# A change to a kernel

A Trainium2 kernel in raw Bass. Each change is traced through the code before it is run; then its result is given, and at the end why.

## The inputs

From the reference program:

~~~python
D_MODEL = 1024
BATCH = 1
SEQ = 256
DEPTH = 1
DEC_BATCH = 8
DEC_SEQ = 8
PAST_LEN = 2048
PAGE_SIZE = 128
MIX_WIDTH = D_MODEL
RET_WIDTH = MIX_WIDTH // 2
RET_HEADS = 4
RET_HEAD_DIM = RET_WIDTH // RET_HEADS
MLSTM_WIDTH = MIX_WIDTH - RET_WIDTH
MLSTM_HEADS = 4
MLSTM_HEAD_DIM = MLSTM_WIDTH // MLSTM_HEADS
CONV_WIDTH = 4
CHUNK = 128
ROPE_BASE = 10000.0
N_EXPERTS = 32
TOP_K = 4
D_FF = D_MODEL
SWIGLU_LIMIT = 7.0
SWIGLU_ALPHA = 1.702
EXPERT_BLOCK = 128
N_MOD = 6
EPS = 1e-6
PROJ_SIZES = (RET_WIDTH, RET_WIDTH, RET_WIDTH, RET_WIDTH, 2 * MLSTM_WIDTH, MLSTM_WIDTH, MLSTM_WIDTH, MLSTM_HEADS, MLSTM_HEADS)
PROJ_COLS = sum(PROJ_SIZES)
kernel_name = 'hybrid_retention_mlstm_moe_step'
_drawn_inputs = setup_inputs
def setup_inputs(seed: int = 0) -> dict:
    key = jax.random.key(seed)
    ks = iter(jax.random.split(key, 32))
    f32 = jnp.float32
    def nrm(shape, scale):
        return jax.random.normal(next(ks), shape, f32) * scale
    return {
        'x_prompt': nrm((BATCH, SEQ, D_MODEL), 1.0),
        'x_sample': nrm((DEC_BATCH, DEC_SEQ, D_MODEL), 1.0),
        'c_prompt': nrm((BATCH, D_MODEL), 1.0),
        'c_sample': nrm((DEC_BATCH, D_MODEL), 1.0),
        'state_ret': nrm((DEPTH, DEC_BATCH, RET_HEADS, RET_HEAD_DIM, RET_HEAD_DIM), 0.5),
        'state_mlstm_c': nrm((DEPTH, DEC_BATCH, MLSTM_HEADS, MLSTM_HEAD_DIM, MLSTM_HEAD_DIM), 0.5),
        'state_mlstm_n': nrm((DEPTH, DEC_BATCH, MLSTM_HEADS, MLSTM_HEAD_DIM), 0.5),
        'state_mlstm_m': nrm((DEPTH, DEC_BATCH, MLSTM_HEADS), 1.0),
        'state_conv': nrm((DEPTH, DEC_BATCH, CONV_WIDTH - 1, 2 * MLSTM_WIDTH), 1.0),
        'w_mod': nrm((DEPTH, D_MODEL, N_MOD * D_MODEL), 0.5 * D_MODEL ** -0.5),
        'b_mod': nrm((DEPTH, N_MOD * D_MODEL), 0.02),
        'g_mix': 1.0 + nrm((DEPTH, D_MODEL), 0.02),
        'g_ffn': 1.0 + nrm((DEPTH, D_MODEL), 0.02),
        'w_in': nrm((DEPTH, D_MODEL, PROJ_COLS), D_MODEL ** -0.5),
        'b_igate': nrm((DEPTH, MLSTM_HEADS), 0.1),
        'b_fgate': jnp.linspace(3.0, 6.0, MLSTM_HEADS, dtype=f32)[None, :] + nrm((DEPTH, MLSTM_HEADS), 0.1),
        'w_conv': nrm((DEPTH, CONV_WIDTH, 2 * MLSTM_WIDTH), CONV_WIDTH ** -0.5),
        'b_conv': nrm((DEPTH, 2 * MLSTM_WIDTH), 0.02),
        'g_ret': 1.0 + nrm((DEPTH, RET_HEADS, RET_HEAD_DIM), 0.02),
        'g_mlstm': 1.0 + nrm((DEPTH, MLSTM_HEADS, MLSTM_HEAD_DIM), 0.02),
        'w_out': nrm((DEPTH, MIX_WIDTH, D_MODEL), MIX_WIDTH ** -0.5),
        'w_router': nrm((DEPTH, D_MODEL, N_EXPERTS), D_MODEL ** -0.5),
        'b_router': nrm((DEPTH, N_EXPERTS), 0.01),
        'w_up': nrm((DEPTH, N_EXPERTS, D_MODEL, 2 * D_FF), D_MODEL ** -0.5),
        'b_up': nrm((DEPTH, N_EXPERTS, 2 * D_FF), 0.02),
        'w_down': nrm((DEPTH, N_EXPERTS, D_FF, D_MODEL), D_FF ** -0.5),
        'b_down': nrm((DEPTH, N_EXPERTS, D_MODEL), 0.02),
        'g_final': 1.0 + nrm((D_MODEL,), 0.02),
    }
def setup_inputs(seed=0):
    import zlib
    import numpy as np
    out = dict(_drawn_inputs(seed))
    spreads = {}
    factors = {'g_ffn': 3.414,
     'g_ret': 7.69,
     'g_mlstm': 8.0,
     'b_router': 5.831,
     'b_up': 8.0,
     'b_down': 33.583,
     'g_final': 9.349}
    for name, (base, spread) in spreads.items():
        noise = np.random.default_rng([zlib.crc32(name.encode()), seed]).standard_normal(out[name].shape)
        drawn = base * np.exp(spread * noise) if base else spread * noise
        out[name] = __import__('jax').numpy.asarray(drawn.astype(out[name].dtype))
    for name, factor in factors.items():
        out[name] = (out[name] * factor).astype(out[name].dtype)
    return out
~~~

## The kernel

This version passes the check below. Parts that the changes do not touch are left out, as marked.

~~~python
import numpy as np
import concourse.bass as bass
from concourse import mybir
from contextlib import ExitStack
D = 1024
KD = D // 128
SEQ, NSEQ, TS = 256, 8, 8
NTOK = SEQ + NSEQ * TS
NT = 3
ROWS = [128, 128, 64]
H = 4
HD = 128
# ... lines 13 to 19 left out
ROUNDS = -(-NTOK // BIG_BLOCK)
# ... lines 21 to 23 left out
def constant_tables():
# ... lines 25 to 27 left out
    t["ident"] = np.eye(128, dtype=f)
    t["ones"] = np.ones((128, 128), f)
    low = i[None, :] <= i[:, None]
    same = (i[:, None] // TS) == (i[None, :] // TS)
# ... lines 32 to 35 left out
    t["maskS"] = sm[:, :64].copy()
    t["maskST"] = np.ascontiguousarray(sm.T)[:, :64].copy()
    t["triS"] = (low & same).T.astype(f)[:, :64].copy()
# ... lines 39 to 43 left out
    pos = np.stack([i, i + 128, PAST + i % TS], 1).astype(f)
# ... lines 45 to 48 left out
    idx = np.stack([i, i, i % TS], 1).astype(f)
    length = np.array([128, 128, TS], f)
    t["qdec"] = np.exp(lg * (idx[:, :, None] + 1)).astype(f).reshape(128, NT * H)
    t["kdec"] = (np.exp(lg * (length[None, :, None] - 1 - idx[:, :, None])) * f(SCALE)).astype(f).reshape(128, NT * H)
    t["seqmask"] = ((i[:, None] // TS) == np.arange(NSEQ)[None, :]).astype(f)
    t["quadmask"] = ((i[:, None] // TS) % 4 == np.arange(4)[None, :]).astype(f)
# ... lines 55 to 59 left out
def gate_selectors():
    s = np.zeros((128, 4, NTOK), np.float32)
    cond = np.concatenate([np.zeros(SEQ, int), 1 + np.arange(NSEQ * TS) // TS])
    for t in range(4):
        s[32 * t + cond, t, np.arange(NTOK)] = 1
    return s.reshape(128, 4 * NTOK)
def build(nc, a):
# ... lines 67 to 72 left out
    with ctx:
        WORDS = 53200
        mem = ctx.enter_context(nc.sbuf_tensor("mem", [128, WORDS], F32))
        psum = ctx.enter_context(nc.psum_tensor("psum", [128, 8, 512], F32))
        def at(off, *shape):
            n = int(np.prod(shape))
            assert off + n <= WORDS, (off, shape)
            v = mem[:, off:off + n]
            if len(shape) == 1:
                return v
            names = "abcd"[:len(shape)]
            return v.rearrange(f"p ({' '.join(names)}) -> p {' '.join(names)}",
                               **{k: s for k, s in zip(names, shape)})
# ... lines 86 to 111 left out
        ident = K("ident")
# ... lines 113 to 125 left out
        m0all = at(take(32), NSEQ, H)
# ... lines 127 to 135 left out
        gate = at(take(NT * 33), NT, 33)
# ... lines 137 to 156 left out
        hT = at(o, KD, NTOK)
        comb = at(o + 1280, 2, H, HD + 1)
        xg = at(o, KD, 128)
        Pg = at(o + 1024, NT, 128); G = at(o + 1408, NTOK)
        o += KD * NTOK
        modr = at(o, 12, 128)
        yd = at(o, 2, 512)
        gateA_p = at(o, D); gateA_s = at(o + D, 512)
# ... lines 165 to 171 stand in the diff
        brow_late = at(o + 1024, 512); modr_late = at(o, 4, 128); nrm = at(o + 512, H, 128); o += 1536
        gateF_p = at(o, D); gateF_s = at(o + D, D)
        xpp = at(o, KD, 3 + SEQ); xps = at(o + KD * (3 + SEQ), KD, NSEQ, 3 + TS)
        o += KD * (3 + SEQ) + KD * NSEQ * (3 + TS)
        o5 = o
        qkT = at(o, KD, NTOK); o += KD * NTOK
        rT = at(o, KD, NTOK); xnT = rT; o += KD * NTOK
        x2 = at(o5, NT, D)
        lgT = at(o5 + 6144, NTOK)
        bias = at(o5 + 3072, 768)
# ... lines 182 to 188 stand in the diff
        vaug = at(o, NT, H, HD + 1); o += NT * H * (HD + 1)
        Wm = at(o, NT, H, 128); o += 1536
        tmpA = at(o, H, 128); wg = at(o, KD, 32); o += 512
        assert o <= WORDS, o
        o = 4 * SLOT
        S0_near = at(o, 2, NSEQ, HD + 1); brow = at(o, 512)
        o += 2 * NSEQ * (HD + 1)
        QM = at(o, 2, NSEQ, 72); QMF = at(o, 2, 576); o += 1152
        vmask0 = at(o, 2, 4, HD); convrow = at(o, D); lgTm = at(o, NTOK); o += 1024
# ... lines 198 to 203 left out
        mlS = at(o, H, NSEQ); o += 32
# ... lines 205 to 207 left out
        def S0(i):
            return S0_near[:, i] if i < 2 else at(2 * SLOT + (i - 2) * NSEQ * (HD + 1), NSEQ, HD + 1)
        SMALL, STORES = 7, 6
        LAST_ORDER = (2, 0, 1)
# ... lines 212 to 219 left out
        def S(name):
            if name not in sems:
                sems[name] = ctx.enter_context(nc.semaphore(name))
            return sems[name]
# ... lines 224 to 254 left out
        def flat(bank0, n):
            return psum[:, bank0:bank0 + -(-n // 512), :].rearrange("p b n -> p (b n)")[:, 0:n]
        def rows_of(t):
            return flat(2 if t < 2 else 6, D)
# ... lines 259 to 301 left out
        def tok(t):
            return slice(128 * t, 128 * t + ROWS[t])
        block = ctx.enter_context(nc.Block())
        @block.sync
        def _(sp):
            sp.dma_start(crow[0:1, :], a["c_prompt"]).then_inc(S("c_in"), 16)
            sp.dma_start(crow[1:9, :], a["c_sample"]).then_inc(S("c_in"), 16)
            sp.dma_start(ident, a["tables"][:, 0:128]).then_inc(S("tables_in"), 16)
# ... lines 310 to 313 left out
            for n in range(NCH):
# ... lines 315 to 318 left out
                if n == 14:
# ... lines 320 to 322 left out
                    rows = a["gate_rows"].rearrange("r (n u c) -> r n u c", n=4, u=4)
                    for u in range(4):
                        sp.dma_start(rows[:, :, u, :], gst[32 * u:32 * u + 32]).then_inc(S("gates_out"), 16)
                    sp.wait_ge(S("gates_out"), 16 * 4)
                    sp.dma_start(gateF_p, a["gate_rows"][0:1, D:2 * D].to_broadcast([128, D])).then_inc(S("gates_in"), 16)
                    sp.dma_start(gateA_p, a["gate_rows"][0:1, 0:D].to_broadcast([128, D])).then_inc(S("gates_in"), 16)
                    sp.dma_start(gateF_s[0:64, :], a["gate_rows"][1:1 + NSEQ, D:2 * D].unsqueeze(1).to_broadcast([NSEQ, TS, D]))                        .then_inc(S("gates_in"), 16)
# ... lines 330 to 332 left out
                if n == 6:
                    sp.dma_start(at(C0 + 128, CW - 128), a["tables"][:, 128:CW]).then_inc(S("more_tables_in"), 16)
                    selectors = a["selectors"].rearrange("p (u t) -> p u t", u=4)
                    sp.dma_start(selS, selectors[:, :, SEQ:NTOK]).then_inc(S("sel_in"), 16)
# ... lines 337 to 342 left out
                    sp.dma_start(m0tok[0:NSEQ * TS, :], a["state_mlstm_m"][0].unsqueeze(1).to_broadcast([NSEQ, TS, H]))\
# ... lines 344 to 361 left out
            def load_last(its):
                for i, c in enumerate(DOWN_ORDER):
                    sp.wait_ge(piece_done[i // 2], its)
# ... lines 365 to 392 left out
            def store_rows():
                for i, t in enumerate(LAST_ORDER):
# ... lines 395 to 397 left out
                    sp.dma_start(dst, x2[0:ROWS[t], t, :]).then_inc(S("y_out"), 16)
# ... lines 399 to 413 left out
        def _(pe):
# ... lines 415 to 449 left out
            def mod_transposed(n):
# ... lines 451 to 453 left out
                pe.transpose(psum[:, q % BANKS, 0:128], modr[:, n, :], ident).then_inc(S("projected"), 1)
# ... lines 455 to 517 left out
            pe.transpose(psum[:, q % BANKS, 0:32], nrow[0:32, :], ident[0:32, 0:32]).then_inc(S("projected"), 1)
# ... lines 519 to 664 left out
            def state_sample(i):
# ... lines 666 to 674 left out
                for u in range(2):
                    rows = slice(32 * u, 32 * u + 32)
# ... lines 677 to 715 left out
            def out_product(t, u, ks=range(KD)):
# ... lines 717 to 720 left out
                for k in ks:
# ... lines 722 to 725 left out
                    for v in range(2):
                        last = pe.matmul(psum[64 * v:64 * v + 64, 6 + u, 0:256], hT[:, k, tok(t)],
# ... lines 728 to 730 left out
            def turn_normed(t):
# ... lines 732 to 735 left out
                for k in range(KD):
                    last = pe.transpose(flat(0, D)[:, 128 * k:128 * k + n], yfin[0:n, t, 128 * k:128 * k + 128],
                                        ident[0:n, 0:n])
                last.then_inc(S("xn2_turned"), 1)
            def route_tile(t):
# ... lines 741 to 743 left out
                for k in range(KD):
                    g = k % 4
                    last = pe.matmul(psum[32 * g:32 * g + 32, 4, tok(t)], wr[:, k, :], hT[:, k, tok(t)],
                                     start=(k < 4), stop=(k >= 4))
                last.then_inc(S("routerT"), 1)
            def turn_logits(t):
# ... lines 750 to 753 left out
                pe.matmul(psum[0:n, 5, 32 * t:32 * t + 32], lgT[:, tok(t)], K("fold"), start=True, stop=True)\
                    .then_inc(S("logits"), 1)
            def turn_rows(t):
# ... lines 757 to 762 left out
                for k in range(KD):
                    last = pe.transpose(rows_of(t)[0:ROWS[t], 128 * k:128 * k + 128], hT[:, k, tok(t)], ident)
# ... lines 765 to 792 left out
            pe.transpose(psum[0:32, 2, 0:128], nT[:, 1, :], ident)
            pe.transpose(psum[0:4, 2, 128:256], Cst[:, 1, :, HD], ident).then_inc(S("n_rows"), 1)
            pe.wait_ge(S("late_copied"), 4)
            for j in range(4):
                last = pe.transpose(psum[:, 3, 128 * j:128 * j + 128], modr_late[:, j, :], ident)
# ... lines 798 to 828 left out
            def gather_first():
# ... lines 830 to 834 left out
                for part in range(3):
                    for t in range(NT):
                        pe.wait_ge(S(f"part{part}"), t + 1)
                        for k in range(KD):
                            last = pe.matmul(psum[:, 4 + k // 4, 128 * (k % 4):128 * (k % 4) + 128],
                                             h2p[:, part, t, dealt(k)], P[:, t, :],
                                             start=False, stop=(part == 2 and t == NT - 1 and k % 4 == 3))
                last.then_inc(S("gathered"), 1)
            def gather(i, count, turned, e=None):
                def products(slots):
                    pe.wait_ge(S("P_ready"), i + 1)
                    for k in range(KD):
                        for part in range(3):
                            for t in range(NT):
                                last = pe.matmul(psum[:, 4 + k // 4, 128 * (k % 4):128 * (k % 4) + slots],
                                                 h2p[:, part, t, dealt(k)], P[:, t, 0:slots],
                                                 start=(part == 0 and t == 0), stop=(part == 2 and t == NT - 1))
# ... lines 852 to 865 left out
            def up_products(slots, weights):
                if slots in (32, 96):
                    w = weights.rearrange("p (l n) -> p l n", l=2)
                    return [(psum[32 * q:32 * q + 32, g, :], slice(32 * g, 32 * g + 32), w[:, :, 256 * q:256 * q + 256])
                            for g in range(slots // 32) for q in range(4)]
                if slots == 64:
                    return [(psum[64 * q:64 * q + 64, lin, :], slice(0, 64),
                             weights[:, D * lin + 512 * q:D * lin + 512 * q + 512])
                            for lin in range(2) for q in range(2)]
                return [(psum[:, b, :], slice(0, 128), weights[:, 512 * b:512 * b + 512]) for b in range(4)]
# ... lines 876 to 889 left out
            def turn_activations(it, slots):
                pe.wait_ge(S("act_ready"), it + 1)
                for j in range(KD * slots // 128):
                    last = pe.transpose(flat(4, D)[:, 128 * j:128 * j + 128],
                                        gt_.rearrange("p u (w i h) -> p u w h i", w=2, h=2)[:, j // 4, j // 2 % 2, j % 2, :],
                                        ident)
                last.then_inc(S("act_turned"), 1)
            def down(it, slots, end=False, acts=actT):
                first = 4 if end else 6
                def place(c, *shape):
                    return last_slot(DOWN_ORDER.index(c), *shape) if end else down_slot(c, *shape)
                home = 0 if end else UP
# ... lines 902 to 905 left out
                for u in range(2):
                    pe.matmul(psum[0:slots, first + u, :], bsel_down[:, 0:slots],
                              bparts[:, 2 * D + 512 * u:2 * D + 512 * u + 512], start=True, stop=False)
                last = [None] * DOWN
                for j in range(pieces):
                    for u in range(2):
                        for q in range(tiles):
# ... lines 913 to 919 left out
                            if last[c] is None:
                                if end:
                                    pe.wait_ge(S(f"last{c}_in"), 16)
                                else:
                                    pe.wait_ge(piece_in[UP + c], 16 * (it + 2))
                            last[c] = pe.matmul(psum[slots * q:slots * q + slots, first + u, :], turned,
                                                place(c, 2, D)[:, piece % 2, 512 * u:512 * u + 512],
                                                start=(j == 0 and q > 0), stop=(j == pieces - 1))
# ... lines 928 to 936 stand in the diff
                for t in range(NT):
                    rows = ROWS[t]
                    last = pe.transpose(psum[:, bank, tok(t)], Pg[0:rows, t, :], ident[0:rows, 0:rows])
                last.then_inc(S("Pg_turned"), 1)
            def expert(e):
                with pe.If(e >= BEHIND):
                    by_size(pe, count_two_back(e), lambda slots: down(e - 2, slots))
                with pe.Else():
# ... lines 945 to 950 left out
                with pe.If(e >= BEHIND):
                    pe.wait_ge(S("y_copied"), e + 1)
# ... lines 953 to 969 left out
            def expert_later(r, e, it, count_before):
# ... lines 971 to 973 left out
                pe.wait_ge(S("y_copied"), it + 1)
                pe.wait_ge(S("gate_ready"), it + 1)
                pe.wait_ge(S("lin_clipped"), it + 1)
                scatter(it, 0)
                scatter(it, 1)
                pe.wait_ge(S("xg_ready"), ig + 2)
                turn_activations(it, SIZES[3])
                pe.wait_ge(S("added"), 3 * it + 1 + CLEARED)
                turn_weights(it, 2)
                scatter(it, 2)
                by_size(pe, count_before, lambda slots: down(it - 1, slots))
# ... lines 985 to 1015 stand in the diff
            gather_first()
            pe.wait_ge(S("counts_ready"), 1)
            def count_two_back(e):
                return pe.value_load(counts_shifted[0:1, bass.ds(e, 1)], min_val=0, max_val=NTOK)
            def count_at(i):
                where = slice(i, i + 1) if isinstance(i, int) else bass.ds(i, 1)
                return pe.value_load(counts_i[0:1, where], min_val=0, max_val=NTOK)
            with pe.Fori(0, NE) as e:
                expert(e)
            by_size(pe, count_at(NE - 1), lambda slots: down(NE - 2, slots))
            most = pe.value_load(counts_i[0:1, NE + 2:NE + 3], min_val=0, max_val=NTOK)
# ... lines 1027 to 1036 left out
        def _(act):
# ... lines 1038 to 1050 left out
            def evac(name, pairs):
                act.wait_ge(S("projected"), Q[name] + 1)
                for dst, src in pairs[:-1]:
                    act.copy(dst, src)
                act.copy(*pairs[-1]).then_inc(S("evacuated"), 1)
# ... lines 1056 to 1072 left out
            def evac_input(k):
                evac(f"xnT{k}", [(xnT[:, k, :], psum[:, bq(f"xnT{k}"), 0:NTOK])])
# ... lines 1075 to 1102 left out
            for n in range(4, 16):
# ... lines 1104 to 1106 left out
                elif name.startswith("mqk"):
                    for m in range(4):
                        k = 4 * int(name[3:]) + m
                        p = psum[:, bq(f"{name}_{m}"), :]
                        evac(f"{name}_{m}", [(xpp[:, k, 3:], p[:, 0:SEQ]),
                                             (xps[:, k, :, 3:], p[:, SEQ:NTOK].rearrange("p (b t) -> p b t", b=NSEQ))])
# ... lines 1113 to 1143 left out
                if name == "mqk1":
                    evac("gates", [(lgTm, psum[:, bq("gates"), 0:NTOK])])
# ... lines 1146 to 1156 left out
                if name == "rv":
                    for h in range(2 * H):
                        evac(f"rT{h}", [(rT[:, h, :], psum[:, bq(f"rT{h}"), 0:NTOK])])
# ... lines 1160 to 1171 left out
            def late_rows(j):
                act.wait_ge(S("late_rows"), j + 1)
                act.copy(modr_late[:, j, :], psum[:, j % 2, 0:128]).then_inc(S("late_copied"), 1)
# ... lines 1175 to 1182 left out
            act.copy(comb[:, 1].rearrange("p (a h) e -> p a h e", a=2), pair_view(2, HD + 1)).then_inc(S("combined"), 1)
            act.wait_ge(S("state_done"), 2)
            act.wait_ge(S("gates_in"), 16 * GATES_IN)
            act.copy(Cst[:, 1].rearrange("p (a h) e -> p a h e", a=2), pair_view(6, HD + 1)).then_inc(S("carried"), 1)
# ... lines 1187 to 1189 left out
            act.dma_start(a["m_s"][0], gt["mt"][TS - 1:64:TS, 2, :]).then_inc(S("state_out"), 16)
# ... lines 1191 to 1196 left out
            act.dma_start(x2[:, 0:2, :], a["x_prompt"][0].rearrange("(t p) d -> p t d", p=128)).then_inc(S("x_in"), 16)
            act.dma_start(x2[0:64, 2, :], a["x_sample"].rearrange("b t d -> (b t) d")).then_inc(S("x_in"), 16)
            def take_mixed(k):
                act.wait_ge(S("proj2"), k + 1)
                act.activation(hT[:, k, :], psum[:, TURN_BANKS[k], 0:NTOK], ACT.Copy, scale=parT[:, k, 31:32])\
# ... lines 1202 to 1205 left out
            act.copy(tmpB[0:32, 0, :], psum[0:32, 2, 0:128])
            act.copy(tmpB[0:4, 1, :], psum[0:4, 2, 128:256]).then_inc(S("n_copied"), 1)
            act.wait_ge(S("late_turned"), 1)
            act.copy(modT[:, 24:40, :], psum[:, 3, :].rearrange("p (t c) -> p t c", t=16)[:, :, 0:9])\
# ... lines 1210 to 1215 left out
            def square_half(t, u):
# ... lines 1217 to 1219 left out
                act.activation(li[0:ROWS[t], u, :], x2[0:ROWS[t], t, 512 * u:512 * u + 512], ACT.Square,
                               accum_out=ss[0:ROWS[t], 3 + i:4 + i]).then_inc(S("squares"), 1)
            def copy_logits(t):
                act.wait_ge(S("routerT"), t + 1)
                act.copy(lgT[:, tok(t)], psum[:, 4, tok(t)]).then_inc(S("lgT_ready"), 1)
            def take_part(t, part):
                n = ROWS[t]
                if part == 0:
                    act.wait_ge(S("h2_rows"), t + 1)
                    src = rows_of(t)[0:n]
                else:
                    act.wait_ge(S(f"rest{part - 1}"), t + 1)
                    src = yfin[0:n, t, :]
                act.copy(h2p[0:n, part, t, :], src).then_inc(S(f"part{part}"), 1)
# ... lines 1234 to 1253 left out
            def copy_gathered(i, count):
                def copy(slots):
                    act.wait_ge(S("gathered"), i + 1)
                    act.copy(xg[:, :, 0:slots], flat(4, D).rearrange("p (k s) -> p k s", k=KD)[:, :, 0:slots])\
                       .then_inc(S("xg_ready"), 1)
                if count is None:
                    copy(128)
                    return
                with act.If(count <= 64):
                    copy(64)
                with act.Else():
                    copy(128)
            def sigmoid(it, slots):
                n = 8 * slots
                act.wait_ge(S("gate_ready"), it + 1)
                act.activation(sg.rearrange("p u n -> p (u n)")[:, 0:n], gt_.rearrange("p u n -> p (u n)")[:, 0:n],
                               ACT.Sigmoid, scale=1.702).then_inc(S("sig_ready"), 1)
            def copy_turned(it, slots, dst, behind_down=False):
                n = 8 * slots
                src = flat(4, n)
# ... lines 1274 to 1276 left out
                if slots == 96:
# ... lines 1278 to 1280 left out
                    act.copy(by_piece[:, 0], by_turn[:, 0])
                    act.copy(by_piece[:, 1], by_turn[:, 1]).then_inc(S("actT_ready"), 1)
                    return
                act.copy(dst.rearrange("p j s -> p (j s)")[:, 0:n], src).then_inc(S("actT_ready"), 1)
            def copy_weights(it):
                act.wait_ge(S("Pg_turned"), it + 1)
                act.wait_ge(S("scattered"), 3 * it + 3)
                act.copy(G, psum[:, 2, 0:NTOK]).then_inc(S("G_ready"), 1)
# ... lines 1289 to 1291 left out
            def expert(r, e, it, count, count_next):
# ... lines 1293 to 1295 left out
                act.copy(yd.rearrange("p u n -> p (u n)"), flat(6, D)).then_inc(S("y_copied"), 1)
# ... lines 1297 to 1299 left out
            def expert_usual_end(count):
# ... lines 1301 to 1303 left out
                copy_weights(NE - 1)
                by_size(act, count, lambda slots: copy_turned(NE - 1, slots, actT_last))
                down_before(NE - 1)
                act.copy(yd.rearrange("p u n -> p (u n)"), flat(6, D)).then_inc(S("y_copied"), 1)
            def last_expert(its):
                act.wait_ge(S("Pg_turned"), its + 1)
                act.copy(G_last, psum[:, 1, 0:NTOK]).then_inc(S("G_ready"), 1)
                act.dma_start(gfin.rearrange("p u n -> p (u n)"), a["g_final"].partition_broadcast(128))\
                    .then_inc(S("gfin_in"), 16)
# ... lines 1313 to 1320 stand in the diff
                    act.activation(actT.rearrange("p j s -> p (j s)")[0:ROWS[t], :], x2[0:ROWS[t], t, :], ACT.Square,
                                   accum_out=ss[0:ROWS[t], t:t + 1]).then_inc(S("squares"), 1)
            act.wait_ge(S("P_zero"), 1)
            act.wait_ge(S("yd_zero"), 1)
            act.nop().then_inc(S("G_ready"), 1)
            act.nop().then_inc(S("actT_ready"), 1)
            act.nop().then_inc(S("y_copied"), 1)
            copy_gathered(0, None)
            act.wait_ge(S("counts_ready"), 1)
            def count_at(i):
                where = slice(i, i + 1) if isinstance(i, int) else bass.ds(i, 1)
                return act.value_load(counts_i[0:1, where], min_val=0, max_val=NTOK)
# ... lines 1333 to 1336 left out
            act.nop().then_inc(S("y_copied"), 1)
            with act.Fori(1, NE - 1) as e:
                expert(0, e, e, count_at(e + 1), count_at(e + 2))
            most = act.value_load(counts_i[0:1, NE + 2:NE + 3], min_val=0, max_val=NTOK)
# ... lines 1341 to 1354 left out
        def _(pool):
# ... lines 1356 to 1367 left out
            def rstd(out, src, scale):
                step(pool.tensor_scalar(out, src, scale, EPS, ALU.mult, ALU.add))
# ... lines 1370 to 1373 left out
            for k in range(KD):
                last = pool.tensor_copy(xps[:, k, :, 0:3], parT[:, k, 7:31].rearrange("p (b j) -> p b j", b=NSEQ))
# ... lines 1376 to 1378 left out
            pool.tensor_copy(cbuf[:, :, 0:3], xpp[:, :, SEQ:SEQ + 3])
            for k in range(KD):
                last = pool.tensor_copy(cbuf[:, k, 3:27].rearrange("p (b j) -> p b j", b=NSEQ), xps[:, k, :, TS:TS + 3])
# ... lines 1382 to 1385 left out
            def mask_queries(i):
                q = (qkT if i >= H else rT)[:, i % H, SEQ:NTOK].rearrange("p (b t) -> p b t", b=NSEQ)
                pool.tensor_copy(QM[:, i % 2, :, 0:TS], q).then_inc(S("qmask_ready"), 1)
# ... lines 1389 to 1428 left out
            def split_bias(part):
                step(pool.tensor_copy(bias_parts[:, part, :], bias))
                first = (0, 64, 96)[part]
                if part < 2:
                    step(pool.tensor_tensor(bias, bias, bias_parts[:, part, :], ALU.subtract))
                for q in range(4):
                    pool.dma_start(bparts[first:first + NE, 768 * q:768 * q + 768],
                                   bias_parts[32 * q:32 * q + 32, part, :]).then_inc(S("bparts_in"), 16)
            def row_rstd(t):
# ... lines 1438 to 1440 left out
                step(pool.tensor_scalar(r, ss[0:n, 3 + 2 * t:4 + 2 * t], ss[0:n, 4 + 2 * t:5 + 2 * t], 1.0 / D,
                                        ALU.add, ALU.mult))
                step(pool.tensor_scalar(r, r, EPS, None, ALU.add))
                pool.tensor_tensor(r, r, halves[0:n, 0:1], ALU.pow).then_inc(S("rstd_ready"), 1)
                pool.wait_ge(S("rstd_ready"), 2 + t)
            for t in range(NT):
                row_rstd(t)
                for part in ((0, 1), (2,), ())[t]:
                    split_bias(part)
            pool.wait_ge(S("h2_rows"), NT)
            pool.memset(G, 0.0)
            pool.wait_ge(S("residual"), 6)
            pool.memset(yd, 0.0).then_inc(S("yd_zero"), 1)
# ... lines 1454 to 1472 left out
            most = pool.value_load(counts_i[0:1, NE + 2:NE + 3], min_val=0, max_val=NTOK)
            def final_rstd():
                for i, t in enumerate(LAST_ORDER):
# ... lines 1476 to 1486 left out
        def _(dve):
# ... lines 1488 to 1493 left out
            def modulate():
                step(STT(coefA, modT[:, 8:16, :], 1.0, parT[:, :, 5:6].to_broadcast([128, KD, 9]), ALU.add, ALU.mult))
                def seqs(v):
                    return v[:, :, SEQ:NTOK].rearrange("p k (b t) -> p k b t", b=NSEQ)
                def cols(v):
                    return v.unsqueeze(3).to_broadcast([128, KD, NSEQ, TS])
                step(TT(seqs(hT), seqs(xnT), cols(coefA[:, :, 1:9]), ALU.mult))
                shift = cols(modT[:, 0:8, 1:9])
                for k in range(KD):
                    TT(seqs(hT)[:, k], seqs(hT)[:, k], shift[:, k], ALU.add)
                    TSC(hT[:, k, 0:SEQ], xnT[:, k, 0:SEQ], coefA[:, k, 0:1], modT[:, k, 0:1], ALU.mult, ALU.add)\
# ... lines 1505 to 1509 left out
            for j in range(4):
                for k in range(KD):
                    wj = parT[:, k, j:j + 1]
                    outs = (qkT[:, k, 0:SEQ], qkT[:, k, SEQ:NTOK].rearrange("p (b t) -> p b t", b=NSEQ))
                    ins = (xpp[:, k, j:j + SEQ], xps[:, k, :, j:j + TS])
                    for y, x in zip(outs, ins):
                        if j == 0:
                            last = TSC(y, x, wj, parT[:, k, 4:5], ALU.mult, ALU.add)
                        else:
                            last = STT(y, x, wj, y, ALU.mult, ALU.add)
# ... lines 1520 to 1550 left out
            TSC(gt["fabs"], gt["fabs"], 1.0, None, ALU.add).then_inc(S("fabs_ready"), 1)
# ... lines 1552 to 1626 left out
            def carry(g, heads=range(H)):
# ... lines 1628 to 1642 left out
                def carry_samples():
                    for h in heads:
                        i = kind * H + h
                        dve.wait_ge(S("stateS_done"), i + 1)
                        first = 6 * (1 - i % 2)
# ... lines 1648 to 1662 left out
            def combine(g):
# ... lines 1664 to 1670 left out
                else:
# ... lines 1672 to 1675 left out
                    TT(cv, cv, pair_view(2, n, w), ALU.add).then_inc(S("combined"), 1)
# ... lines 1677 to 1743 left out
            step(STT(coefF, modT[:, 32:40, :], 1.0, parT[:, :, 6:7].to_broadcast([128, KD, 9]), ALU.add, ALU.mult))
            step(dve.memset(pos, 0.0))
            dve.wait_ge(S("x_in"), 64)
            def residual(t, u):
# ... lines 1748 to 1750 left out
                xs, gated = x2[0:n, t, cols], yfin[0:n, t, cols]
                if t < 2:
                    step(TT(gated, psum[0:n, 6 + u, :], gateA_p[:, cols], ALU.mult))
                else:
                    for v in range(2):
                        last = TT(gated[:, 256 * v:256 * v + 256], psum[64 * v:64 * v + 64, 6 + u, 0:256],
                                  gateA_s[64 * v:64 * v + 64, 256 * u:256 * u + 256], ALU.mult)
                    step(last)
                TT(xs, xs, gated, ALU.add).then_inc(S("residual"), 1)
            def normalise(t):
                n = ROWS[t]
                dve.wait_ge(S("rstd_ready"), 2 + t)
                TSC(yfin[0:n, t, :], x2[0:n, t, :], rs[0:n, t:t + 1], None, ALU.mult).then_inc(S("xn2_ready"), 1)
            def modulate_tile(t):
                dve.wait_ge(S("xn2_turned"), t + 1)
                src = flat(0, D).rearrange("p (k s) -> p k s", k=KD)
                if t < 2:
                    for k in range(KD):
                        last = TSC(hT[:, k, tok(t)], src[:, k, :], coefF[:, k, 0:1], modT[:, 24 + k, 0:1],
                                   ALU.mult, ALU.add)
                    last.then_inc(S("h2_ready"), 1)
                    return
                def seqs(v):
                    return v.rearrange("p k (b t) -> p k b t", b=NSEQ)
                def cols(v):
                    return v.unsqueeze(3).to_broadcast([128, KD, NSEQ, TS])
                dst = seqs(hT[:, :, SEQ:NTOK])
                step(TT(dst, seqs(src[:, :, 0:64]), cols(coefF[:, :, 1:9]), ALU.mult))
                TT(dst, dst, cols(modT[:, 24:32, 1:9]), ALU.add).then_inc(S("h2_ready"), 1)
            def leave_rest(t, part):
                n = ROWS[t]
                dve.wait_ge(S(f"part{part}"), t + 1)
                rest = yfin[0:n, t, :]
                if part == 0:
# ... lines 1785 to 1787 left out
            def choose(t):
                n = ROWS[t]
                dve.wait_ge(S("logits"), t + 1)
                TT(logit[0:n, t, :], psum[0:n, 5, 32 * t:32 * t + 32], brout[0:n, :], ALU.add)\
# ... lines 1792 to 1802 left out
                for k in range(4):
                    if k == 0:
                        last = TSC(route[0:n, t, :], K("eidx")[0:n, :], idxf[0:n, t, 0:1], None, ALU.is_equal)
                    else:
                        last = STT(route[0:n, t, :], K("eidx")[0:n, :], idxf[0:n, t, k:k + 1], route[0:n, t, :],
                                   ALU.is_equal, ALU.add)
# ... lines 1809 to 1847 left out
            def weighted(r, e, slots, turned):
                if turned is not None:
                    dve.wait_ge(S("Pg_turned"), turned)
                first = r * 128 if isinstance(r, int) else None
                sl = K("slots")[:, bass.ds(r * 128, 128)] if first is None else K("slots")[:, first:first + slots]
                for t in range(NT):
                    n = ROWS[t]
                    last = TSC(Pg[0:n, t, :].rearrange("p (q s) -> p q s", s=slots),
                               sl[0:n, :].unsqueeze(1).to_broadcast([n, 128 // slots, slots]),
                               pos[0:n, t, bass.ds(e, 1)], gate[0:n, t, bass.ds(e, 1)], ALU.is_equal, ALU.mult)
                last.then_inc(S("Pg_ready"), 1)
            def weights(r, e, count, turned=None):
                by_size(dve, count, lambda slots: weighted(r, e, 128 if slots == 96 else slots, turned))
            def swiglu(it, slots):
                n = 8 * slots
                g_, s_, l_ = (v.rearrange("p u n -> p (u n)")[:, 0:n] for v in (gt_, sg, li))
                gate_in = flat(0, n)
                lin_in = psum[:, 0, 256:512] if slots == 32 else flat(slots // 64, n)
# ... lines 1866 to 1874 left out
                STT(l_, l_, 1.0, g_, ALU.add, ALU.mult).then_inc(S("lin_gated"), 1)
# ... lines 1876 to 1878 left out
            def expert(r, e, it, before, count, count_before):
                one_hot(r, e + 1, r * (NE + 1) + e + 1)
                weights(*before, count_before, it)
# ... lines 1882 to 1889 left out
                dve.wait_ge(S("added"), 3 * it + 3 + CLEARED)
            def no_addition():
                for t in range(NT):
                    dve.nop().then_inc(S("added"), 1)
            def add_scattered(it):
                for t in range(NT):
                    dve.wait_ge(S("scattered"), 3 * it + t + 1)
                    v = acc[:, t, :] if t < 2 else acc[:, 2, 0:512]
                    src = flat((2, 0, 3)[t], D if t < 2 else 512)
# ... lines 1899 to 1920 stand in the diff
                    last = TT(acc[0:64, 2, cols], psum[64 * u:64 * u + 64, 0, :], gateF_s[0:64, cols], ALU.mult)
                finish_step(last)
# ... lines 1923 to 1929 stand in the diff
                    dve.wait_ge(S("rstd3"), i + 1)
                    STT(x2[0:n, t, :], x2[0:n, t, :], rs[0:n, t:t + 1], gfin.rearrange("p u n -> p (u n)")[0:n, :],
                        ALU.mult, ALU.mult).then_inc(S("y_final"), 1)
                add_last(0)
                dve.wait_ge(S("gfin_in"), 16)
                scale(0)
                add_last(1)
                scale(1)
# ... lines 1938 to 1949 left out
            for t in range(NT):
# ... lines 1951 to 1954 left out
                step(TSC(gate[0:n, t, 0:NE], pexp[0:n, t, :], nmax[0:n, t:t + 1], None, ALU.mult))
            for part in range(3):
                dve.wait_ge(S(f"part{part}"), NT)
            dve.memset(acc, 0.0).then_inc(S("acc_zero"), 1)
            dve.wait_ge(S("acc_zero"), 1)
            def count_at(i):
                where = slice(i, i + 1) if isinstance(i, int) else bass.ds(i, 1)
                return dve.value_load(counts_i[0:1, where], min_val=0, max_val=NTOK)
            one_hot(0, 1, 1)
            count = count_at(1)
            weights(0, 0, count)
# ... lines 1966 to 1969 left out
            most = dve.value_load(counts_i[0:1, NE + 2:NE + 3], min_val=0, max_val=NTOK)
            with dve.If(most <= BIG_BLOCK):
                weights(0, NE - 1, count_at(NE))
                finish(NE)
            with dve.Else():
# ... lines 1975 to 1979 left out
                weights(ROUNDS - 1, NE - 1, None)
                finish(NE * ROUNDS)
_OUTS = [("y_prompt", (1, SEQ, D)), ("y_sample", (NSEQ, TS, D)),
         ("ret_p", (1, 1, H, HD, HD)), ("c_p", (1, 1, H, HD, HD)), ("n_p", (1, 1, H, HD)), ("m_p", (1, 1, H)),
         ("conv_p", (1, 1, 3, D)),
         ("ret_s", (1, NSEQ, H, HD, HD)), ("c_s", (1, NSEQ, H, HD, HD)), ("n_s", (1, NSEQ, H, HD)),
         ("m_s", (1, NSEQ, H)), ("conv_s", (1, NSEQ, 3, D))]
def kernel(**inputs):
# ... lines 1988 to 2013 left out
    aps["gate_rows"] = nc.dram_tensor("gate_rows", (32, 2 * D), mybir.dt.float32, kind="Internal").ap()
# ... lines 2015 to 2017 left out
~~~

## The check

Each version is built for the chip and then run in the instruction-level simulator with its race detector on. The run must end, and the outputs must be finite and agree with the reference within bounds. A version can fail by a data race, a semaphore race, a deadlock, NaN or inf, wrong values, a read of memory that it has not written, or a refusal by the build. The simulator fills memory that was never written with NaN and refuses most reads of bytes that still belong to an earlier tile.

## Change 1, to the kernel above

~~~diff
--- before.py
+++ after.py
@@ -165,7 +165,7 @@
         o += 1536
         modT = at(o, 48, 9); o += 432
         rk = at(o, NT, 512); rv = at(o + 1536, NT, 512); yfin = at(o, NT, D); prow = at(o + 1536, D)
-        acc = yfin; o += 3072
+        acc = yfin; sumT_p = at(o, KD, SEQ); sumT_s = at(o + KD * SEQ, KD, NSEQ * TS); o += 3072
         mo = at(o, NT, 512); rg = at(o + 1536, NT, 512); xin = at(o, NT, D)
         h2p = at_bf(o, 3, NT, D); o += 3072
         rq = at(o, NT, 512); crow = at(o, D)
@@ -182,7 +182,7 @@
         bias_parts = at_bf(o5 + 3840, 3, 768)
         gt_ = at(o5 + 3072, 2, 512); sg = at(o5 + 4096, 2, 512); li = at(o5 + 5120, 2, 512)
         actT = at(o5 + 6144, KD, 128); bparts = at_bf(o5 + 7168, 3 * D)
-        gfin = li; yd_gated = sg; yd_last_gated = gt_
+        gfin = li
         yd_last = at(2 * SLOT, 2, 512); G_last = at(2 * SLOT + D, NTOK)
         actT_last = at(2 * SLOT + 2 * D, KD, 128)
         assert o5 + 7168 + 1536 <= WORDS, o5 + 8704
@@ -928,9 +928,11 @@
                 for c in range(DOWN):
                     last[c].then_inc(piece_done[home + c], 1)
             def scatter(it, t):
-                for u in range(2):
-                    out = psum[:, (2, 0)[t] + u, :] if t < 2 else psum[64 * u:64 * u + 64, 3, :]
-                    last = pe.matmul(out, G[:, tok(t)], yd[:, u, :], start=True, stop=True)
+                for k in range(4 * t, 4 * t + 4) if t < 2 else range(KD):
+                    out = flat((2, 0)[t], D)[:, 256 * (k % 4):256 * (k % 4) + 256] if t < 2 else \
+                        psum[:, 3, 64 * k:64 * k + 64]
+                    last = pe.matmul(out, yd[:, k // 4, 128 * (k % 4):128 * (k % 4) + 128],
+                                     G[:, 0:SEQ] if t < 2 else G[:, SEQ:NTOK], start=True, stop=True)
                 last.then_inc(S("scattered"), 1)
             def turn_weights(n, bank):
                 pe.wait_ge(S("Pg_ready"), n + 1)
@@ -985,31 +987,41 @@
             def last_expert(its, count, acts):
                 pe.wait_ge(S("G_ready"), its + 1)
                 pe.wait_ge(S("added"), 3 * its + CLEARED)
+                def turn_sum(t):
+                    for k in range(KD):
+                        if t < 2:
+                            out = flat((2, 6)[t], D)[:, 128 * k:128 * k + 128]
+                            part = sumT_p[:, k, tok(t)]
+                        else:
+                            out = psum[64 * (k // 4):64 * (k // 4) + 64, 0, 128 * (k % 4):128 * (k % 4) + 128]
+                            part = sumT_s[:, k, :]
+                        pe.matmul(out, part, ident, start=(k % 4 == 0), stop=False)
+                def samples(weights, u, rows, end):
+                    return pe.matmul(psum[64 * u:64 * u + 64, 0, :], weights[:, tok(2)], rows[:, u, :],
+                                     start=False, stop=end)
+                def prompt(t, weights, rows, end):
+                    for u in range(2):
+                        last = pe.matmul(psum[:, (2, 6)[t] + u, :], weights[:, tok(t)], rows[:, u, :],
+                                         start=False, stop=end)
+                    return last
                 turn_weights(its, 1)
+                turn_sum(2)
+                turn_sum(0)
                 by_size(pe, count, lambda slots: down(its - 1, slots, True, acts))
                 pe.wait_ge(S("G_ready"), its + 1)
                 pe.wait_ge(S("y_copied"), its + 1)
-                def samples(weights, rows, first):
-                    for u in range(2):
-                        if not first:
-                            pe.wait_ge(S("y_copied"), its + 2 + u)
-                        last = pe.matmul(psum[64 * u:64 * u + 64, 0, :], weights[:, tok(2)], rows[:, u, :],
-                                         start=first, stop=not first)
-                    return last
-                def prompt(t, weights, rows, first):
-                    for u in range(2):
-                        last = pe.matmul(psum[:, (2, 6)[t] + u, :], weights[:, tok(t)], rows[:, u, :],
-                                         start=first, stop=not first)
-                    return last
-                samples(G, yd, True)
-                pe.wait_ge(S("y_gated"), 2)
-                prompt(0, G, yd_gated, True)
+                for u in range(2):
+                    samples(G, u, yd, False)
+                prompt(0, G, yd, False)
                 pe.wait_ge(S("G_ready"), its + 2)
-                samples(G_last, yd_last, False).then_inc(S("last_scattered"), 1)
-                pe.wait_ge(S("y_gated"), 4)
-                prompt(0, G_last, yd_last_gated, False).then_inc(S("last_scattered"), 1)
-                prompt(1, G, yd_gated, True)
-                prompt(1, G_last, yd_last_gated, False).then_inc(S("last_scattered"), 1)
+                pe.wait_ge(S("y_copied"), its + 2)
+                samples(G_last, 0, yd_last, True)
+                pe.wait_ge(S("y_half_copied"), 1)
+                samples(G_last, 1, yd_last, True).then_inc(S("last_scattered"), 1)
+                prompt(0, G_last, yd_last, True).then_inc(S("last_scattered"), 1)
+                turn_sum(1)
+                prompt(1, G, yd, False)
+                prompt(1, G_last, yd_last, True).then_inc(S("last_scattered"), 1)
             pe.nop().then_inc(S("bsel_down_ready"), 1)
             for c in range(DOWN):
                 pe.nop().then_inc(piece_in[UP + c], 16)
@@ -1313,8 +1325,6 @@
                 for c in range(DOWN):
                     act.wait_ge(piece_done[c], its + 1)
                 act.copy(yd_last[:, 0, :], psum[:, 4, :]).then_inc(S("y_copied"), 1)
-                act.wait_ge(S("y_gated"), 3)
-                act.copy(yd_last[:, 1, :], psum[:, 5, :]).then_inc(S("y_copied"), 1)
                 for i, t in enumerate(LAST_ORDER):
                     act.wait_ge(S("x3_ready"), i + 1)
                     act.wait_ge(S("squares"), 9 + i)
@@ -1899,22 +1909,9 @@
                     TT(v, v, src, ALU.add).then_inc(S("added"), 1)
             def finish(its):
                 finish_step = chained(dve, "finish_step")
-                finish_step(dve.tensor_copy(acc[0:64, 2, 512:D], acc[64:128, 2, 0:512]))
-                for t in LAST_ORDER:
-                    n = ROWS[t]
-                    gate = gateF_p if t < 2 else gateF_s[0:64]
-                    finish_step(TT(acc[0:n, t, :], acc[0:n, t, :], gate, ALU.mult))
-                    finish_step(TT(x2[0:n, t, :], x2[0:n, t, :], acc[0:n, t, :], ALU.add))
-                    if t == 0:
-                        dve.wait_ge(S("y_copied"), its + 1)
-                        for u in range(2):
-                            TT(yd_gated[:, u, :], yd[:, u, :], gateF_p[:, 512 * u:512 * u + 512], ALU.mult)\
-                                .then_inc(S("y_gated"), 1)
                 for c in range(DOWN):
                     dve.wait_ge(piece_done[c], its + 1)
-                TT(yd_last_gated[:, 1, :], psum[:, 5, :], gateF_p[:, 512:D], ALU.mult).then_inc(S("y_gated"), 1)
-                dve.wait_ge(S("y_copied"), its + 2)
-                TT(yd_last_gated[:, 0, :], yd_last[:, 0, :], gateF_p[:, 0:512], ALU.mult).then_inc(S("y_gated"), 1)
+                dve.tensor_copy(yd_last[:, 1, :], psum[:, 5, :]).then_inc(S("y_half_copied"), 1)
                 dve.wait_ge(S("last_scattered"), 1)
                 for u in range(2):
                     cols = slice(512 * u, 512 * u + 512)
@@ -1923,7 +1920,9 @@
                 TT(x2[0:64, 2, :], x2[0:64, 2, :], acc[0:64, 2, :], ALU.add).then_inc(S("x3_ready"), 1)
                 def add_last(t):
                     dve.wait_ge(S("last_scattered"), 2 + t)
-                    TT(x2[:, t, :], x2[:, t, :], flat((2, 6)[t], D), ALU.add).then_inc(S("x3_ready"), 1)
+                    gated = (sg, gt_)[t].rearrange("p u n -> p (u n)")
+                    finish_step(TT(gated, flat((2, 6)[t], D), gateF_p, ALU.mult))
+                    TT(x2[:, t, :], x2[:, t, :], gated, ALU.add).then_inc(S("x3_ready"), 1)
                 def scale(i):
                     t = LAST_ORDER[i]
                     n = ROWS[t]
~~~

### Trace

1. The diff, hunk by hunk.
   - Hunk 1 adds `sumT_p` (8 x 256 words) and `sumT_s` (8 x 64 words) over `acc`/`yfin`.
   - Hunk 2 drops `yd_gated` and `yd_last_gated`, which aliased `sg` and `gt_`.
   - Hunk 3 makes `scatter` feature-major: `yd` is stationary, G is moving, in banks 2-3, 0-1 and 3.
   - Hunk 4 rewrites `last_expert` on PE: `turn_sum` into banks 0, 2-3 and 6-7, the products added on top, and waits on `y_copied` and `y_half_copied`.
   - Hunk 5 removes the ACT copy of bank 5.
   - Hunk 6 removes the early gating on DVE, adds a DVE copy of bank 5, and drops `y_gated`.
   - Hunk 7 gates the prompt sum into `sg` or `gt_` before the addition to x2.

2. Layout of the running sum. `sumT_p` takes words 0-2047 and `sumT_s` words 2048-2559 of the 3072-word region. `add_scattered` is unchanged: `v = acc[:, t, :] if t < 2 else acc[:, 2, 0:512]`.
   - t=0: words 0-1023 are k 0..3 of `sumT_p`. PSUM columns `256 * (k % 4)` of `flat(2, D)` carry the same k in the same order.
   - t=1: words 1024-2047 are k 4..7, from `flat(0, D)`.
   - t=2: words 2048-2559 are 8 x 64, from bank 3 at `64 * k`.
   Sources and homes agree word for word. `dve.memset(acc, 0.0)` covers all 3072 words before the first addition.

3. The product. lhsT is `yd[:, k // 4, 128 * (k % 4):...]`, [slots, 128 features]; rhs is `G[:, 0:SEQ]`, [slots, 256], or `G[:, SEQ:NTOK]`, [slots, 64]. `lhsT.T @ rhs` gives features by tokens, which is what step 2 needs. k=0 takes features 0-127, k=5 takes 640-767 (u=1, columns 128-255) and k=7 takes 896-1023. Each output stays in one bank: 256-column pieces begin at 0 or 256 of a bank, and the 64-column ones end at 512. All operands are fp32 SBUF, output fp32 PSUM.

4. Do two or more `start=True` products in one bank damage each other? By the Trainium skill's page on PSUM, the first flag clears bits and not data, and nothing here accumulates onto an earlier piece. Each column is written once with start, so the values remain.

5. Are the banks of `scatter` still guarded? The sets per t are the old ones: 2-3, 0-1, 3. `expert_later` still waits `added` at `3 * it + 1 + CLEARED` before `turn_weights(it, 2)` and `scatter(it, 2)`. The three `scattered` increments per iteration remain. G is overwritten by ACT only after `scattered` reaches `3 * it + 3`, and the t=2 product is the last reader of G. The t=2 call also reads all of `yd`, so a later `down` on PE follows every reader. The waits of `expert` at the left-out lines cannot be checked, but the banks behind each increment are unchanged.

6. Entry of `last_expert`. With its = 32, PE waits `G_ready` at 33: one nop plus 32 `copy_weights`. So ACT has finished reading bank 2. It then waits `added` at `3 * its + CLEARED`, so DVE has read banks 0-3 and written the whole sum. `turn_sum(2)` and `turn_sum(0)` come after both waits. They read complete data and write banks 0, 2 and 3, which no engine reads. `turn_weights(its, 1)` uses bank 1, and ACT's copy of `G_last` reads bank 1 while PE writes other banks.

7. `turn_sum` values. lhsT `sumT_p[:, k, tok(t)]` is [128 features, 128 tokens], rhs `ident`: the output is tokens by features at columns 128k. For t=2 lhsT is [128, 64] and the output is [64, 128] at partition 0 or 64, column `128 * (k % 4)`. That matches the later reader `psum[64 * u:64 * u + 64, 0, :]` with u = k // 4.

8. Flags. Could `start=(k % 4 == 0)` lose a piece? For t=0, k=0 clears bank 2 and k=4 clears bank 3. Pieces k=1..3 find clear bits and overwrite, setting them. For t=2, k=0 clears quadrants 0-1 of bank 0 and k=4 quadrants 2-3; the skill's PSUM page gives the zero region as bank by written quadrants, so the halves are independent. Afterwards every bit of the 512 columns is set, and `samples` and `prompt` with `start=False` add. Between them PE runs only `down(..., True, acts)`, with `first = 4`, banks 4-5. Bank 1's transposes precede `turn_sum`. No foreign start reaches banks 0, 2 or 3.

9. Banks 6-7 for t=1. They held the previous expert's output, copied by ACT into `yd`. PE waits `y_copied` at `its + 1` = 33 before any use. The count is 2 nops, 30 loop trips (e = 1..30) and one in `expert_usual_end`: 33. `turn_sum(1)` comes after it, so no ACT read is open. Its start flags clear both banks, then four `prompt` products add.

10. `yd_last`. ACT writes half 0 from bank 4 and raises `y_copied` to 34; DVE writes half 1 from bank 5 after `piece_done[c] >= its + 1` for every c, and raises `y_half_copied` to 1. PE reads half 0 after 34, and half 1 first in `samples(G_last, 1, ...)`, after `y_half_copied`. `prompt(0, G_last, ...)` reads both halves later on the same queue. Do ACT and DVE meet in a bank? Banks 4 and 5 differ. The slot under `yd_last` was last read by PE products that precede `down`, whose increment both copiers await. `y_half_copied` has one increment and one wait in whichever branch of `most` is taken.

11. Does anything still wait on a removed increment? The printed waits on `y_gated` (2, 3, 4) are all deleted, as is the wait for `its + 3` of `y_copied`. ACT goes from the bank 4 copy to `x3_ready`, DVE waits `last_scattered` 1, and PE raises it after step 10's two copies. No cycle appears: the chain is `down`, copies, products, DVE.

12. Overwrites of the sum. After `last_scattered` 1, DVE writes `acc[0:64, 2, cols]`, words 2048-3071. This covers `sumT_s`, read by `turn_sum(2)`, earlier on PE; the tensor engine page says matmuls complete in program order, so the increment covers it. Does it touch what `turn_sum(1)` reads later? That is `sumT_p`, words 0-2047: disjoint. No other printed writer touches those words in the tail.

13. Gating. Previously x2 received gated pieces; now `sumT + G yd + G_last yd_last` is gated once, and each term appears once for t=0, 1 and 2. The sample part uses `gateF_s` on a PSUM half that already holds the sum, so the removed half-copy is not missed. In `add_last`, `gated` is `sg` for t=0 and `gt_` for t=1; `gfin` is `li`, a third buffer. The last sigmoid and the transposes of `gt_` precede the last `down`. `finish_step` separates the write of `gated` from its read, as the same-engine hazard requires. One PSUM tensor input per TT is legal.

14. Tail bank overlap. DVE reads bank 0 while PE writes 2-3, reads 2-3 after `last_scattered` 2 while PE writes 6-7, and reads 6-7 after 3. No bank is shared at one time.

15. Weighing. No fault was found. The riskiest new access is the late PE read of the DVE-written sum with partial-bank starts. It is closed by `pe.wait_ge(S("added"), 3 * its + CLEARED)` for the data and by `start=(k % 4 == 0)` for the bits. The remaining risk lies in left-out waits of the usual `expert` and in `last_slot`, neither of which shows a conflict. The forecast is a pass.

Verdict before the run: it passes the check (chance of passing: 88 in 100).

### Result

The version passed the check. It also gave the right result on a Trainium2 chip.

## Why change 1 passed

A near version failed with a data race:

~~~text
RaceCondition: Single-core race (core 0)
WRITE(mem) without proper synchronization with prior op READ(mem) which is PE instruction #6118, but this WRITE is only synchronized with PE instructions through #6117.
Prior Instruction I-2874 :  PE Matmult out=[dt.float32@psum_set+3072:[[4096, 128], [1, 128]]] in=[dt.float32@mem_set+24576:[[53200, 128], [1, 128]], dt.float32@mem_set+34113:[[53200, 128], [1, 128]]] start_tensor_calc=True stop_tensor_calc=False tile_size=(128, 128) tile_position=(0, 0) 
[cut]
~~~

From that version to this one:

~~~diff
--- before.py
+++ after.py
@@ -1921,6 +1921,7 @@
                 def add_last(t):
                     dve.wait_ge(S("last_scattered"), 2 + t)
-                    finish_step(TT(acc[:, t, :], flat((2, 6)[t], D), gateF_p, ALU.mult))
-                    TT(x2[:, t, :], x2[:, t, :], acc[:, t, :], ALU.add).then_inc(S("x3_ready"), 1)
+                    gated = (sg, gt_)[t].rearrange("p u n -> p (u n)")
+                    finish_step(TT(gated, flat((2, 6)[t], D), gateF_p, ALU.mult))
+                    TT(x2[:, t, :], x2[:, t, :], gated, ALU.add).then_inc(S("x3_ready"), 1)
                 def scale(i):
                     t = LAST_ORDER[i]
~~~

The new layout was easiest to break at the late read of the running sum. `sumT_p` lies over `acc`, and `turn_sum(1)` reads `sumT_p[:, k, tok(1)]` for all eight k only after `prompt(0, G_last, yd_last, True).then_inc(S("last_scattered"), 1)`. DVE's `add_last(0)` starts once `last_scattered` reaches 2, which does not cover those reads.

The near version wrote its gated product to `acc[:, 0, :]`. That is words 0-1023, the home of k 0..3 of `sumT_p`. The message fits. PSUM offset 3072 is bank 6, column 0, and start is True and stop False, as in `turn_sum(1)` at k=0. The write is ordered through #6117, likely the last `prompt(0, ...)` product that carries the increment, and #6118 is the next one. The message does not print the write. The DVE side follows from the diff, whose changed lines are the only difference between the failing version and the passing one.

This version writes `gated = (sg, gt_)[t]`, which lies apart from `acc`. The only tail writes left in `acc` are `acc[0:64, 2, cols]`, words 2048-3071, outside `sumT_p`. `turn_sum(2)` precedes `last_scattered` 1. The rule comes from the code and the message: a semaphore covers reads up to its increment, not later ones on that queue.

The trace in hindsight. The forecast was right. Step 12 decided it: it asks whether the tail writes touch what `turn_sum(1)` reads later, and finds words 2048-3071 apart from words 0-2047. Step 13 completes it with `sg` and `gt_` as targets. The recount holds: 2 nops, 30 trips and 1 more give `y_copied` 33. Step 15 names the read after the DVE write as riskiest, while the near version failed on the reverse order, a write before a read had finished. Step 5 and the `expert` counts in steps 6 and 9 rest partly on left-out lines, as does step 10's claim on the slot under `yd_last`. The passing run shows no conflict there, and the chip run gave the right result.

To carry over. When an accumulator is kept under a second name and a later matmul reads it again, check each tail write to any alias against the last such read, and confirm that the semaphore the writer waits for is incremented after that read, or that the words are disjoint.
